# A change to a kernel

A Trainium2 kernel in raw Bass. Each change is traced through the code before it is run; then its result is given, and at the end why.

## The inputs

From the reference program:

~~~python
D_MODEL = 1024
BATCH = 1
SEQ = 512
DEPTH = 2
N_A = DEPTH // 2
N_B = DEPTH - N_A
H_A = 4
DK_A = D_MODEL // H_A
DV_A = 2 * DK_A
WIDTH_A = H_A * DV_A
CHUNK = 128
ROPE_BASE_A = 10000.0
H_B = 16
QK_NOPE = 128
QK_ROPE = 64
V_HEAD = 128
Q_LORA = 768
KV_LORA = 512
WIDTH_B = H_B * V_HEAD
Q_BLOCK = 128
ROPE_BASE_B = 10000.0
IN_A = H_A * DK_A * 2 + WIDTH_A + WIDTH_A
IN_B = Q_LORA + WIDTH_B
DEEPNORM_ALPHA = (2.0 * DEPTH) ** 0.25
DEEPNORM_BETA = (8.0 * DEPTH) ** -0.25
DEPTH_2 = 1
MIX_WIDTH = D_MODEL
POOL_WIDTH = MIX_WIDTH // 2
POOL_WINDOWS = (2, 4, 8, 16)
N_POOL_GROUPS = len(POOL_WINDOWS)
POOL_GROUP = POOL_WIDTH // N_POOL_GROUPS
NA_WIDTH = MIX_WIDTH - POOL_WIDTH
NA_HEAD_DIM = 64
NA_HEADS = NA_WIDTH // NA_HEAD_DIM
GRID_W = 64
WIN_ROWS = 8
WIN_COLS = 16
COL_BLOCK = 16
COL_BAND = 2 * WIN_COLS
N_COL_BLOCKS = GRID_W // COL_BLOCK
D_FF = 4 * D_MODEL
IN_WIDTH = POOL_WIDTH + 3 * NA_WIDTH
EPS = 1e-6
_drawn_inputs = setup_inputs
def setup_inputs(seed=0):
    out = dict(first_inputs(seed))
    for name, value in second_inputs(seed + 1).items():
        if name != "x":
            out[name + "_2"] = value
    return out
def setup_inputs(seed=0):
    import zlib
    import numpy as np
    out = dict(_drawn_inputs(seed))
    spreads = {}
    factors = {'b_q_norm': 8.0,
     'kv_norm': 8.0,
     'norm_mix_g_2': 4.723,
     'norm_mlp_g_2': 3.364,
     'final_g_2': 2.868}
    for name, (base, spread) in spreads.items():
        noise = np.random.default_rng([zlib.crc32(name.encode()), seed]).standard_normal(out[name].shape)
        drawn = base * np.exp(spread * noise) if base else spread * noise
        out[name] = __import__('jax').numpy.asarray(drawn.astype(out[name].dtype))
    for name, factor in factors.items():
        out[name] = (out[name] * factor).astype(out[name].dtype)
    return out
~~~

## The kernel

This version passes the check below. Parts that the changes do not touch are left out, as marked.

~~~python
from contextlib import ExitStack
import numpy as np
import concourse.bass as bass
from concourse import mybir
F32 = mybir.dt.float32
F32R = mybir.dt.float32r
BF16 = mybir.dt.bfloat16
ALU = mybir.AluOpType
ACT = mybir.ActivationFunctionType
AX = mybir.AxisListType.X
P = 128
SEQ = 512
DM = 1024
TT = SEQ // P
KX = DM // P
# ... lines 16 to 19 left out
HA, DKA, DVA = 4, 256, 512
VT = DVA // P
HB, NOPE, ROPE, VH = 16, 128, 64, 128
QLORA, KVLORA = 768, 512
KQ, KC = QLORA // P, KVLORA // P
PAIRS = HB // 2
SCALE_B = float(NOPE + ROPE) ** -0.5
# ... lines 27 to 33 left out
SCALE_N = float(DHN) ** -0.5
BAND_START = [min(max(j * BLK - 8, 0), GRID - BAND) for j in range(NBLK)]
BIAS_W = BAND + 16
DFF = 4 * DM
KF = DFF // P
# ... lines 39 to 44 stand in the diff
M0 = B0 + 5
BO = M0 + 3 * PAIRS
L0 = BO + 8
WO = L0 + 8
UP = WO + 4
DN = UP + 16
PANELS = DN + 16
APART = (B0, L0, UP)
# ... lines 53 to 61 left out
        self.eng, self.sem, self.n, self.i, self.per = eng, sem, 0, 0, 0
# ... lines 63 to 72 left out
def program(nc, t, out):
    with ExitStack() as ctx:
        def sb(name, shape, dt=F32, where=ctx):
            return where.enter_context(nc.sbuf_tensor(name, shape, dt))
# ... lines 77 to 79 left out
        def sem(name):
            return ctx.enter_context(nc.semaphore(name))
        bank = [ctx.enter_context(nc.psum_tensor(f"bank{i}", [P, 512], F32)) for i in range(8)]
# ... lines 83 to 95 left out
        xhi = sb("xhi", [P, KX, SEQ], F32R)
        xlo = sb("xlo", [P, KX, SEQ], F32R)
        xres = sb("xres", [P, TT, DM])
        grow = sb("grow", [P, DM])
        ident = sb("ident", [P, P])
# ... lines 101 to 124 left out
        with ExitStack() as h:
# ... lines 126 to 131 left out
            kr_hi = sb("kr_hi", [P, SEQ], F32R, h)
            kr_lo = sb("kr_lo", [P, 2, SEQ], F32R, h)
            rope_b = sb("rope_b", [P, 2, SEQ], F32, h)
            mask = sb("mask", [P, SEQ], F32, h)
            rtmp = grow[:, :].rearrange("p (a n) -> p a n", a=2)
# ... lines 137 to 145 stand in the diff
                qr = sb("qr", [P, 2, SEQ], F32R, g)
                kn_hi = sb("kn_hi", [P, 2, SEQ], F32R, g)
                kn_lo = sb("kn_lo", [P, 2, SEQ], F32R, g)
                vb_hi = sb("vb_hi", [P, TT, 2 * VH], F32R, g)
# ... lines 150 to 204 left out
        w_lo = sem("w_lo")
        f_hi = sem("f_hi")
        f_lo = sem("f_lo")
        half_done = sem("half_done")
        aux = {n: sem(f"ld_{n}") for n in ("x", "const", "decay", "kr", "rows", "rows2", "ropeb", "bias",
# ... lines 210 to 249 left out
        b_w = sem("b_w")
        b_wl = sem("b_wl")
# ... lines 252 to 259 left out
        b_clo = sem("b_clo")
        b_ql = sem("b_ql")
        b_qss = sem("b_qss")
        b_qms = sem("b_qms")
        b_qsd = sem("b_qsd")
        b_qrs = sem("b_qrs")
        b_qtok = sem("b_qtok")
        b_qtl = sem("b_qtl")
# ... lines 268 to 273 stand in the diff
        b_krlo = sem("b_krlo")
        m_q = sem("m_q")
        m_qr32 = sem("m_qr32")
        m_qhi = sem("m_qhi")
        m_qlo = sem("m_qlo")
# ... lines 279 to 336 left out
        def parts(p):
            if p in APART:
                return whi_a, wlo_a
            i = (p + sum(p > b for b in APART)) % 2
            return whi[i], wlo[i]
        def split_dots(pe, dst, a_hi, a_lo, b_hi, b_lo, start, stop):
            pe.matmul(dst, a_hi, b_hi, start=start, stop=False)
            pe.matmul(dst, a_hi, b_lo, start=False, stop=False)
            return pe.matmul(dst, a_lo, b_hi, start=False, stop=stop)
        block = ctx.enter_context(nc.Block())
        @block.sync
        def _(sp):
            def load(p, width=PAN, n=0):
                if p >= 2:
                    sp.wait_ge(w_lo, 2 * n + 2 * (p - 1))
                sp.dma_start(stage[p % 2][:, 0:width],
                             t["w"][bass.ds(n + p, 1), :, 0:width].rearrange("a p n -> (a p) n")
                             ).then_inc(landed[p % 2], 16)
            for c in range(4):
                r = slice(c * 512, (c + 1) * 512)
                sp.dma_start(stage[0][:, r], t["w"][0, :, r]).then_inc(first[c] if c < 3 else landed[0], 16)
            load(1)
            sp.dma_start(rope_a[:, :, :], t["rope_a"]).then_inc(aux["const"], 16)
            sp.dma_start(ident[:, :], t["ident"]).then_inc(aux["const"], 16)
            sp.dma_start(cols[:, :], t["cols"]).then_inc(aux["const"], 16)
# ... lines 362 to 368 stand in the diff
                    sp.dma_start(t["o_spill"][bass.ds(2 * pair + e, 1), :, :].rearrange("a p n -> (a p) n"),
                                 gt[:, e, :]).then_inc(m_st[e], 16)
            for j in range(6):
                load(M0 + j, PANEL if j % 3 == 0 else PAN)
            with sp.Fori(1, PAIRS // 2) as i:
                for s in range(2):
                    load(M0 + 3 * s, PANEL, 6 * i)
                    store(2 * i + (s - 2))
                    load(M0 + 3 * s + 1, PAN, 6 * i)
                    load(M0 + 3 * s + 2, PAN, 6 * i)
            load(BO)
            store(PAIRS - 2)
            load(BO + 1)
            sp.wait_ge(m_kv, 4 * PAIRS)
            for c4 in range(4):
                if c4 == 3:
                    load(BO + 2)
# ... lines 386 to 390 left out
            with sp.Fori(0, (L0 + 2 - BO) // 2) as i:
                for j in range(2):
                    load(BO + 3 + j, PAN, 2 * i)
            load(L0 + 5)
# ... lines 395 to 407 left out
            load(L0 + 6)
            load(L0 + 7)
            band(2)
            band(3)
            for p in range(WO, UP):
                load(p)
            with sp.Fori(0, (PANELS - UP) // 2) as i:
                for j in range(2):
                    load(UP + j, PAN, 2 * i)
# ... lines 417 to 423 left out
        def _(pool):
            def split_lo(p, width=PAN, n=0):
                for s in range(2):
                    pool.wait_ge(w_hi, 2 * n + (2 * p + s + 1))
                    r = slice(s * width // 2, (s + 1) * width // 2)
                    hi, lo = parts(p)
                    pool.tensor_tensor(lo[:, r], stage[p % 2][:, r], hi[:, r].bitcast(F32), ALU.subtract
                                       ).then_inc(w_lo, 1)
            for c in range(4):
                r = slice(c * 512, (c + 1) * 512)
                pool.wait_ge(f_hi, c + 1)
                pool.tensor_tensor(wlo[0][:, r], stage[0][:, r], whi[0][:, r].bitcast(F32), ALU.subtract
                                   ).then_inc(w_lo if c >= 2 else f_lo, 1)
            split_lo(1)
            with pool.Fori(1, AO // 2) as i:
                for j in range(2):
                    split_lo(j, PAN, 2 * i)
            split_lo(AO)
# ... lines 442 to 444 left out
                    pool.wait_ge(a_o, 4 * HA)
                pool.tensor_tensor(ar_lo[:, kk, :], oT[:, kk, :], ar_hi[:, kk, :].bitcast(F32), ALU.subtract
                                   ).then_inc(ar_l, 1)
            split_lo(AO + 1)
# ... lines 449 to 456 stand in the diff
            with pool.Fori(0, (L0 - BO) // 2) as i:
                for j in range(2):
                    split_lo(BO + j, PAN, 2 * i)
            for p in range(L0, L0 + 6):
                split_lo(p)
            def quarter(p, s):
                (hi, lo), r = parts(p), slice(s * PAN // 4, (s + 1) * PAN // 4)
                pool.wait_ge(w_hi, 2 * p + s // 2 + 1)
                last = pool.tensor_tensor(lo[:, r], stage[p % 2][:, r], hi[:, r].bitcast(F32), ALU.subtract)
                if s % 2:
                    last.then_inc(w_lo, 1)
# ... lines 468 to 488 left out
            split_lo(WO + 1)
            for p in range(WO + 2, UP + 1):
                split_lo(p)
            with pool.Fori(0, (PANELS - UP - 2) // 2) as i:
                for j in range(2):
                    split_lo(UP + 1 + j, PAN, 2 * i)
            split_lo(PANELS - 1)
        @block.tensor
        def _(pe):
            def panel(p, nk):
                return [w[:, 0:PANEL // nk * nk if nk == KQ else PAN].rearrange("p (k n) -> p k n", k=nk)
                        for w in parts(p)]
            def need(p, n, nk, k):
                if k in (0, nk // 2):
                    pe.wait_ge(w_lo, 2 * n + (2 * p + 1 + (k > 0)))
            def tiles(p, n, nk, parts, moving, lo, hi, before, signal):
                wh, wl = panel(p, nk)
                for m in range(lo, hi):
                    before(m)
                    for k in range(nk):
                        if m == lo:
                            need(p, n, nk, k)
                        c = slice(m * P, (m + 1) * P)
                        last = split_dots(pe, parts[m][:, :], wh[:, k, c], wl[:, k, c],
                                          moving[0][:, k, :], moving[1][:, k, :], k == 0, k == nk - 1)
                    last.then_inc(signal, 1)
            def token_tiles(p, n, nk, k0, dst, start, stop, before, signal):
                wh, wl = panel(p, nk)
                for q in range(TT):
                    before(q)
                    for k in range(nk):
                        if q == 0:
                            need(p, n, nk, k)
                        r = slice(q * P, (q + 1) * P)
                        last = split_dots(pe, dst(q), xhi[:, k0 + k, r], xlo[:, k0 + k, r],
                                          wh[:, k, :], wl[:, k, :], start and k == 0, stop and k == nk - 1)
                    if stop:
                        last.then_inc(signal, 1)
                if not stop:
                    last.then_inc(half_done, 1)
            def nothing(_):
                pass
            def turn_x(src, ready, count, q):
                pe.wait_ge(ready, count + q + 1)
                for k in range(KX):
                    last = pe.transpose(bank[2 * q + k // 4][:, k % 4 * P:k % 4 * P + P],
                                        src[:, q, k * P:(k + 1) * P], ident[:, :])
                    if k % 4 == 3:
                        last.then_inc(xt_t, 1)
            def first_product(src, ready, count, round_, p, signal, turned):
                def half(c, q, k0=0, k1=4):
                    wh, wl = panel(p + c, 4)
                    pe.wait_ge(xt_lo, KX * round_ + 2 * q + c + 1)
                    for k in range(k0, k1):
                        if q == 0:
                            need(p + c, 0, 4, k)
                        r = slice(q * P, (q + 1) * P)
                        last = split_dots(pe, bank[2 * q][:, :], xhi[:, 4 * c + k, r], xlo[:, 4 * c + k, r],
                                          wh[:, k, :], wl[:, k, :], c == 0 and k == 0, c == 1 and k == 3)
# ... lines 548 to 563 left out
                half(0, 3).then_inc(half_done, 1)
                half(1, 2, 2, 4).then_inc(signal, 1)
                half(1, 3).then_inc(signal, 1)
            def project_out(p0, nk, hi, lo, a0, free=None, turn=None, order=range(TT)):
                def half(n, j, first):
                    wh, wl = panel(p0 + j, 2)
                    for b in range(2):
# ... lines 571 to 573 left out
                        for q in order if first and b == 0 else range(TT):
                            if first and b == 0 and free:
                                free(q)
                            for c in range(2):
                                w = slice(c * 512, c * 512 + 512)
                                r = slice(q * P, (q + 1) * P)
                                last = split_dots(pe, bank[2 * q + c][:, :], hi[:, kk % 4, r], lo[:, kk % 4, r],
                                                  wh[:, b, w], wl[:, b, w], first and kk == 0, False)
                    last.then_inc(half_done, 1)
# ... lines 583 to 587 left out
                for q, j in LAST:
# ... lines 589 to 591 left out
                    wh, wl = panel(p, 2)
                    for kk, c in ((0, 0), (0, 1), (1, 0), (1, 1)) if q == 0 else ((0, 0), (1, 0), (0, 1), (1, 1)):
# ... lines 594 to 596 left out
                        w = slice(c * 512, c * 512 + 512)
                        r = slice(q * P, (q + 1) * P)
                        last = split_dots(pe, bank[2 * q + c][:, :], hi[:, 2 * j + kk, r], lo[:, 2 * j + kk, r],
                                          wh[:, kk, w], wl[:, kk, w], False, j == 1 and kk == 1)
                        if j == 1 and kk == 1:
                            last.then_inc(y_done, 1)
                    if (q, j) == (3, 0):
                        last.then_inc(half_done, 1)
            A, B, E, O = bank[0:4], bank[4:8], bank[0::2], bank[1::2]
# ... lines 606 to 608 left out
            def rest(h, n):
                token_tiles(A0 + 2, n, 4, 0, lambda q: A[q][:, :], True, False,
                            lambda q: pe.wait_ge(a_gt, 4 * h + (q + 1)), a_v)
                token_tiles(A0 + 3, n, 4, 4, lambda q: A[q][:, :], False, True, nothing, a_v)
                pe.wait_ge(a_qklo, 4 * h + 4)
                for kt in range(TT):
                    for d in range(2):
                        r = slice(kt * P, (kt + 1) * P)
                        last = split_dots(pe, B[kt][:, 0:SEQ - kt * P], qk_hi[:, 2 + d, r], qk_lo[:, 2 + d, r],
                                          qk_hi[:, d, kt * P:], qk_lo[:, d, kt * P:], d == 0, d == 1)
                    last.then_inc(a_s, 1)
                tiles(A0 + 4, n, KX, A, (xhi, xlo), 0, 2, lambda m: pe.wait_ge(a_vlo, 4 * h + (m + 1)), a_g)
                pe.wait_ge(a_vlo, 4 * h + 4)
                for q in range(TT):
                    pe.wait_ge(a_slo, 4 * h + (q + 1))
                    for kt in range(q + 1):
                        r = slice(KT_AT[kt] + (q - kt) * P, KT_AT[kt] + (q - kt + 1) * P)
                        last = split_dots(pe, B[q][:, :], s_hi[:, r], s_lo[:, r], v_hi[:, kt, :], v_lo[:, kt, :],
                                          kt == 0, kt == q)
                    last.then_inc(a_o, 1)
                tiles(A0 + 5, n, KX, A[2:], (xhi, xlo), 0, 2, nothing, a_g)
                pe.wait_ge(aux["const"], 48)
                pe.wait_ge(a_on, 4 * h + 4)
                for j in range(VT):
                    for q in range(TT):
                        last = pe.transpose(B[j][:, q * P:(q + 1) * P], work[:, q, j * P:(j + 1) * P], ident[:, :])
                    last.then_inc(a_t, 1)
            wh, wl = panel(A0, KX)
            for k in range(KX):
                c = k // 2
                f = [slice(m * P, (m + 1) * P) for m in range(2)]
                pe.wait_ge(f_hi, c + 1)
                pe.wait_ge(xt_hi, k + 1)
                for m in range(2):
                    pe.matmul(B[m][:, :], wh[:, k, f[m]], xhi[:, k, :], start=k == 0, stop=False)
                pe.wait_ge(xt_lo, k + 1)
                for m in range(2):
                    pe.matmul(B[m][:, :], wh[:, k, f[m]], xlo[:, k, :], start=False, stop=False)
                pe.wait_ge(w_lo if c >= 2 else f_lo, c - 1 if c >= 2 else c + 1)
                for m in range(2):
                    last = pe.matmul(B[m][:, :], wl[:, k, f[m]], xhi[:, k, :], start=False, stop=k == KX - 1)
                    if k == KX - 1:
                        last.then_inc(a_qk, 1)
            tiles(A0 + 1, 0, KX, B[2:], (xhi, xlo), 0, 2, nothing, a_qk)
            rest(0, 0)
            with pe.Fori(1, HA) as h:
                n = 6 * h
                tiles(A0, n, KX, B, (xhi, xlo), 0, 2, lambda m: pe.wait_ge(a_ot, 4 * h + (m + 1)), a_qk)
                tiles(A0 + 1, n, KX, B[2:], (xhi, xlo), 0, 2, lambda m: pe.wait_ge(a_ot, 4 * h + (m + 3)),
                      a_qk)
                rest(h, n)
# ... lines 660 to 662 left out
            first_product(xres, n_x, 0, 1, B0, b_c, 2)
            token_tiles(B0 + 2, 0, 4, 0, lambda q: O[q][:, :], True, False, nothing, b_ql)
            pe.wait_ge(b_ctok, TT)
            for j in range(KC):
                for q in range(TT):
# ... lines 668 to 689 stand in the diff
                for s in range(2):
                    n = 6 * it
                    p = M0 + 3 * s
                    def c(per, k):
# ... lines 694 to 699 left out
                    wh, wl = panel(p + 1, KC)
                    for q in range(TT):
                        for k in range(KC):
                            r = slice(q * P, (q + 1) * P)
                            last = split_dots(pe, bank[2 + q // 2][:, q % 2 * 256:q % 2 * 256 + 256],
                                              c_hi[:, k, r], c_lo[:, k, r], wh[:, k, 256:512], wl[:, k, 256:512],
# ... lines 706 to 708 left out
                    def score(e, q, i):
                        w = (q + 1) * P
                        r = slice(q * P, w)
# ... lines 712 to 721 left out
                    def turn(e, i):
# ... lines 723 to 728 left out
                        last = pe.transpose(dst[min(kt, 2)][:, at:at + P], prob[:, src:src + P], ident[:, :])
                        if i in (3, 6, 9):
                            last.then_inc(m_t, 1)
                    def attend(e, dst):
                        for kt in range(TT):
                            if kt < 3:
                                pe.wait_ge(m_ptlo, c(6, 3 * e + kt + 1))
                            r = slice(KT_AT[kt], KT_AT[kt] + SEQ - kt * P)
                            last = split_dots(pe, dst[:, kt * P:], vb_hi[:, kt, e * VH:(e + 1) * VH],
# ... lines 738 to 740 left out
                    def gate_product(m, i):
                        wh, wl = panel(p + 2, KX)
                        k, f = i // 3, slice(m * P, (m + 1) * P)
                        if m == 0 and i % 3 == 0:
                            need(p + 2, n, KX, k)
                        left, right = ((wh, xhi), (wh, xlo), (wl, xhi))[i % 3]
# ... lines 747 to 778 left out
            def mix(g):
# ... lines 780 to 785 left out
                split_dots(pe, bank[(2, 3, 0, 2)[g]][:, :], wp_hi[:, g, :], wp_lo[:, g, :], pool_hi[:, :], pool_lo[:, :],
                           True, True).then_inc(l_mix, 1)
            def feature(p, m, i, signal):
                k = i // 3
                wh, wl = panel(p, KX)
                if m == 0 and i % 3 == 0:
                    need(p, 0, KX, k)
                left, right = ((wh, xhi), (wh, xlo), (wl, xhi))[i % 3]
# ... lines 794 to 814 left out
            def mixed(kk, b):
                wh, wl = panel(WO + kk // 2, 2)
                q, c = b // 2, b % 2
                r, w = slice(q * P, (q + 1) * P), slice(c * 512, c * 512 + 512)
                hi, lo = (xhi, xlo) if kk < 4 else (cr_hi, cr_lo)
                return split_dots(pe, bank[b][:, :], hi[:, kk % 4, r], lo[:, kk % 4, r], wh[:, kk % 2, w],
                                  wl[:, kk % 2, w], kk == 0, kk == KX - 1)
# ... lines 822 to 907 left out
            for b in (0, 1, 2, 3, 4, 5, 6, 7):
                if b == 2:
# ... lines 910 to 912 left out
                    last.then_inc(half_done, 1)
# ... lines 914 to 918 left out
            last.then_inc(half_done, 1)
            for q, j in LAST:
# ... lines 921 to 929 left out
                if (q, j) == (3, 0):
                    last.then_inc(half_done, 1)
            for s in range(2):
                pe.wait_ge(xt_lo, 3 * KX + 4 * (s + 1))
                r = slice(256 * s, 256 * s + 256)
                for m in range(3):
# ... lines 936 to 938 left out
                    wh, wl = panel(UP + m // 2, KX)
# ... lines 940 to 955 left out
        def _(act):
            def split_hi(p, used=None, count=0, width=PAN, n=0):
                act.wait_ge(landed[p % 2], 8 * n + 16 * (p // 2 + 1))
                if used is not None:
                    act.wait_ge(used, count)
                for s in range(2):
                    r = slice(s * width // 2, (s + 1) * width // 2)
                    act.activation(parts(p)[0][:, r], stage[p % 2][:, r], ACT.Copy).then_inc(w_hi, 1)
            def copy(dst, src, signal, scale=1.0):
                act.activation(dst, src, ACT.Copy, scale=scale).then_inc(signal, 1)
            def first_tiles(src, hi, k0=0, count=4):
                for kk in range(k0, k0 + count):
                    copy(hi[:, kk, :], src[:, kk, :], ar_h)
            def project_out(p0, nk, src, hi, done, ready=None):
# ... lines 970 to 972 left out
                def half(j, n, k):
                    split_hi(p0 + j, half_done, n + (done + j - 1), PAN, n)
                    for b in range(2):
                        copy(hi[:, (2 * j + b) % 4, :], src[:, bass.ds(k + (2 * j + b), 1), :].rearrange(
# ... lines 977 to 980 left out
            def norms(y0, ln=None, rms=None, squares_to=None, scratch=None, round_=None, next_panel=None, done=0):
# ... lines 982 to 995 left out
                def transposed(q):
                    for c in range(2):
                        act.wait_ge(xt_t, KX * (round_ - 1) + 2 * q + c + 1)
                        copy(xhi[:, 4 * c:4 * c + 4, q * P:(q + 1) * P],
                             bank[2 * q + c][:, :].rearrange("p (k n) -> p k n", k=4), xt_hi)
                split_hi(next_panel)
                if ln is None:
# ... lines 1003 to 1007 left out
                    split_hi(next_panel + 1, half_done, done)
# ... lines 1009 to 1011 left out
                elif rms is None:
# ... lines 1013 to 1015 left out
                    split_hi(next_panel + 1, half_done, done)
# ... lines 1017 to 1021 left out
                else:
# ... lines 1023 to 1027 left out
                    split_hi(next_panel + 1, half_done, done)
# ... lines 1029 to 1038 left out
            for c in range(4):
                r = slice(c * 512, (c + 1) * 512)
                act.wait_ge(first[c] if c < 3 else landed[0], 16)
                copy(whi[0][:, r], stage[0][:, r], f_hi)
                act.wait_ge(xt_ld[c], 16)
                for k in (2 * c, 2 * c + 1):
                    copy(xhi[:, k, :], xt_view[:, k, :], xt_hi)
# ... lines 1046 to 1048 left out
            act.dma_start(xres[:, :, :], t["x"]).then_inc(aux["x"], 16)
            A, B, E, O = bank[0:4], bank[4:8], bank[0::2], bank[1::2]
            def head(h, last=False):
                n = 6 * h
                split_hi(A0 + 1, a_g, 4 * h + 4, PAN, n)
                act.wait_ge(a_dec, 4 * h + 4)
                act.dma_start(decay[:, :], t["decay"][bass.ds(h, 1), :, :].rearrange("a p n -> (a p) n")
                              ).then_inc(aux["decay"], 16)
                for m in range(4):
                    if m % 2 == 0:
                        split_hi(A0 + 2 + m // 2, a_qk, 4 * h + (m + 2), PAN, n)
                    act.wait_ge(a_q32, 4 * h + (m + 1))
                    copy(qk_hi[:, m, :], work[:, m % 2 * 2, :], a_qkhi)
                split_hi(A0 + 4, half_done, h + 1, PAN, n)
                for q in range(TT):
                    act.wait_ge(a_v, 4 * h + (q + 1))
                    copy(v_hi[:, q, :], A[q][:, :], a_vhi)
                split_hi(A0 + 5, a_v, 4 * h + 4, PAN, n)
                for kt in range(TT):
                    act.wait_ge(a_dec, 4 * h + (kt + 5))
                    copy(s_hi[:, KT_AT[kt]:KT_AT[kt] + SEQ - kt * P], work[:, kt, 0:SEQ - kt * P], a_shi)
# ... lines 1070 to 1074 left out
                split_hi(A0 + 6, a_g, 4 * h + 6, PAN, n)
# ... lines 1076 to 1087 left out
            def outputs(k):
                if k == HA * VT - 4:
                    act.wait_ge(a_ot, 4 * HA + 4)
                elif k == 4:
                    act.dma_start(rows[:, :, :], t["ln"][0]).then_inc(aux["rows"], 16)
                    split_hi(AO + 1, a_g, 4 * HA + 4)
            project_out(AO, HA * VT, oT, ar_hi, HA, outputs)
# ... lines 1095 to 1106 stand in the diff
                               ).then_inc(b_css, 1)
            act.wait_ge(b_cms, 1)
            act.activation(small[:, 1, 0:TT], small[:, 0, 0:TT], ACT.Sqrt).then_inc(b_csd, 1)
            act.wait_ge(b_crs, 1)
            for q in range(TT):
                copy(c_tok[:, q, :], E[q][:, :], b_ctok, small[:, 2, q:q + 1])
            split_hi(B0 + 3, b_c, TT)
# ... lines 1114 to 1120 stand in the diff
                               ).then_inc(b_qss, 1)
            split_hi(M0, b_ql, TT, PANEL)
            for q in range(TT):
                act.wait_ge(b_ql, TT + q + 1)
                act.activation(q_tok[:, q, 512:768], E[q][:, 0:256], ACT.Square, accum_out=small[:, 3, q:q + 1]
# ... lines 1126 to 1129 left out
                copy(q_tok[:, q, 0:512], O[q][:, :], b_qtok, small[:, 2, 4 + q:5 + q])
            for j in range(KQ):
                act.wait_ge(b_qt, j + 1)
                copy(ql_hi[:, j, :], bank[j][:, :], b_qhi, cols[:, COL_QG + j:COL_QG + j + 1])
            act.wait_ge(b_kr32, 1)
            copy(kr_hi[:, :], rtmp[:, 0, :], b_krhi)
            def pairs(it, last=False):
                for s in range(2):
                    n = 6 * it
                    p = M0 + 3 * s
                    def c(per, k):
                        return 2 * per * it + (per * s + k)
                    split_hi(p + 1, m_g, c(2, 2), PAN, n)
                    act.wait_ge(m_q, c(3, 2))
                    copy(qn_hi[:, 0, :], bank[4][:, :], m_qhi)
                    act.wait_ge(m_qr32, c(1, 1))
                    for e in range(2):
                        f = slice(ROPE * e, ROPE * e + ROPE)
                        copy(qr[f, e, :], rtmp[f, 0, :], m_qhi)
                    act.wait_ge(m_q, c(3, 3))
                    copy(qn_hi[:, 1, :], bank[5][:, :], m_qhi)
                    split_hi(p + 2, m_q, c(3, 3), PAN, n)
                    for m in range(2):
                        act.wait_ge(m_kv, c(4, m + 1))
                        copy(kn_hi[:, m, :], bank[m][:, :], m_kvhi)
                    for m in range(2):
                        act.wait_ge(m_kv, c(4, m + 3))
                        copy(vb_hi[:, 2 * m:2 * m + 2, :].rearrange("p t n -> p (t n)"), bank[2 + m][:, :], m_kvhi)
# ... lines 1158 to 1165 left out
                    def turned(e, b):
                        w = (512, 384, 384)[b]
                        act.wait_ge(m_t, c(6, 3 * e + b + 1))
                        copy(pt_hi[:, (0, 512, 896)[b]:(0, 512, 896)[b] + w], bank[1 + e + b][:, 0:w], m_pthi)
# ... lines 1170 to 1174 left out
                    split_hi(p + 3, m_kv, c(4, 4), PANEL, n)
# ... lines 1176 to 1190 left out
            def outputs_b(k):
                if k == 4:
                    split_hi(BO + 1, m_g, 2 * PAIRS + 2)
                    act.wait_ge(m_og, 2 * PAIRS + 2)
                    act.dma_start(rows2[:, :, :], t["ln"][1]).then_inc(aux["rows2"], 16)
                    act.dma_start(grow[:, :], t["grow"][0]).then_inc(aux["grow"], 16)
                    act.dma_start(bias[:, :, :, :], t["bias"]).then_inc(aux["bias"], 16)
                    act.dma_start(edge[:, :, :], t["edge"]).then_inc(aux["edge"], 16)
# ... lines 1199 to 1203 left out
            act.dma_start(grow[:, :], t["grow"][1]).then_inc(aux["grow"], 16)
            act.dma_start(wp[:, :, :], t["wp"]).then_inc(aux["wp"], 16)
            act.dma_start(mixT[:, 0:2, :], t["static"]).then_inc(aux["static"], 16)
            split_hi(L0 + 2, y_done, 4 * TT)
            act.wait_ge(aux["wp"], 16)
            for q in range(TT):
                act.wait_ge(l_v, q + 1)
                copy(v_tok[:, q, :], E[q][:, :], l_vt)
            act.wait_ge(half_done, HA + 17)
            copy(wp_hi[:, :, :], wp[:, :, :], l_w)
            split_hi(L0 + 3, l_v, TT)
            act.wait_ge(l_vt, TT)
            act.dma_start(t["v_spill"].rearrange("(t p) n -> p t n", p=P), v_tok[:, :, :]).then_inc(vst, 16)
            def static(b):
                act.wait_ge(aux["static"], 16)
                for e in range(2):
                    other = slice(DHN * (1 - e), DHN * (1 - e) + DHN)
                    for a in range(2):
                        copy(nz[b][other, 1 + 2 * a, e, :], mixT[other, a, :], l_mk)
            def band_hi(hp):
# ... lines 1224 to 1227 left out
                copy(nv_hi[:, b, :, :], nv[:, b, :, :], l_bhi)
            def padded(g):
                act.wait_ge(l_u, g + 1)
                copy(upad[g][:, PAD:PAD + SEQ], bank[(1, 3, 0, 1)[g]][:, :], l_up)
            def pooled_hi(g):
# ... lines 1233 to 1235 left out
                copy(pool_hi[:, :], win[:, 0, 0:SEQ], l_phi)
            def mixed(g):
                act.wait_ge(l_mk, 8)
                act.wait_ge(l_mix, g + 1)
                copy(mixT[:, g, :], bank[(2, 3, 0, 2)[g]][:, :], l_mo, cols[:, COL_PS + g:COL_PS + g + 1])
            def queries(hp):
                z = nz[hp % 2]
                act.wait_ge(l_q, 2 * hp + 1)
                for e in range(2):
                    f = slice(DHN * e, DHN * e + DHN)
                    copy(by_block(z[f, 0, e, :]), from_rows(bank[0][f, :]), l_qhi)
            def keys(hp):
                z = nz[hp % 2]
                act.wait_ge(l_q, 2 * hp + 2)
                for e in range(2):
                    f = slice(DHN * e, DHN * e + DHN)
                    copy(z[f, 2, e, :], bank[1][f, :], l_qhi, SCALE_N)
# ... lines 1253 to 1273 left out
            for i in range(NS + 3):
# ... lines 1275 to 1304 left out
                if i in (12, 13):
# ... lines 1306 to 1308 left out
                    act.activation(parts(WO)[0][:, r], stage[w][:, r], ACT.Copy).then_inc(w_hi, 1)
# ... lines 1310 to 1341 left out
            act.dma_start(grow[:, :], t["grow"][2]).then_inc(aux["grow"], 16)
# ... lines 1343 to 1381 left out
        def _(dve):
            own = Own(dve, dv)
            def lo_of(dst, src, hi, signal):
                dve.tensor_tensor(dst, src, hi.bitcast(F32), ALU.subtract).then_inc(signal, 1)
# ... lines 1386 to 1398 left out
            def norms(y0, ln=None, rms=None, gb=None, centred=None, result=None, round_=None):
# ... lines 1400 to 1434 left out
                def transposed(q):
                    for c in range(2):
                        dve.wait_ge(xt_hi, KX * round_ + 2 * q + c + 1)
                        lo_of(xlo[:, 4 * c:4 * c + 4, q * P:(q + 1) * P],
                              bank[2 * q + c][:, :].rearrange("p (k n) -> p k n", k=4),
                              xhi[:, 4 * c:4 * c + 4, q * P:(q + 1) * P], xt_lo)
# ... lines 1441 to 1504 left out
            for k in range(KX):
                dve.wait_ge(xt_hi, k + 1)
                lo_of(xlo[:, k, :], xt_view[:, k, :], xhi[:, k, :], xt_lo)
            A, B, E, O = bank[0:4], bank[4:8], bank[0::2], bank[1::2]
            dve.wait_ge(aux["const"], 48)
            cos, sin = rope_a[:, 0, :], rope_a[:, 1, :]
            with dve.Fori(0, HA) as h:
                own.enter(h, 17)
                for a in range(2):
# ... lines 1514 to 1524 left out
                    for m in range(2):
                        dve.wait_ge(a_qkhi, 4 * h + (2 * a + m + 1))
                        lo_of(qk_lo[:, 2 * a + m, :], work[:, 2 * m, :], qk_hi[:, 2 * a + m, :], a_qklo)
                for q in range(TT):
                    dve.wait_ge(a_vhi, 4 * h + (q + 1))
                    lo_of(v_lo[:, q, :], A[q][:, :], v_hi[:, q, :], a_vlo)
                dve.wait_ge(aux["decay"], 16 * h + 16)
# ... lines 1532 to 1536 left out
                for kt in range(TT):
                    w = SEQ - kt * P
                    dve.wait_ge(a_shi, 4 * h + (kt + 1))
                    lo_of(s_lo[:, KT_AT[kt]:KT_AT[kt] + w], work[:, kt, 0:w], s_hi[:, KT_AT[kt]:KT_AT[kt] + w], a_slo)
# ... lines 1541 to 1571 left out
                gated(2)
                gated(3)
            own.leave(HA)
            project_out(HA * VT, oT, ar_hi, ar_lo, 0)
            dve.wait_ge(aux["rows"], 16)
# ... lines 1577 to 1583 stand in the diff
            dve.wait_ge(b_csd, 1)
            dve.reciprocal(small[:, 2, 0:TT], small[:, 1, 0:TT]).then_inc(b_crs, 1)
            dve.wait_ge(aux["ropeb"], 16)
            def rotate(src, signal):
                own.mark(dve.tensor_tensor(rtmp[:, 0, :], src, rope_b[:, 0, :], ALU.mult))
                for g in range(4):
                    a, b = 32 * g, 32 * (g ^ 1)
                    own.mark(dve.tensor_tensor(rtmp[b:b + 32, 1, :], src[a:a + 32, :], rope_b[a:a + 32, 1, :],
                                               ALU.mult))
                own.settle()
                dve.tensor_tensor(rtmp[:, 0, :], rtmp[:, 0, :], rtmp[:, 1, :], ALU.add).then_inc(signal, 1)
            for j in range(KC):
# ... lines 1596 to 1601 stand in the diff
                own.settle()
                dve.tensor_scalar(small[:, 0, 4 + q:5 + q], small[:, 0, 4 + q:5 + q], 1.0 / QLORA, RMS_EPS, ALU.mult,
                                  ALU.add).then_inc(b_qms, 1)
                dve.wait_ge(b_qsd, q + 1)
                dve.reciprocal(small[:, 2, 4 + q:5 + q], small[:, 1, 4 + q:5 + q]).then_inc(b_qrs, 1)
                dve.wait_ge(b_qrs, q + 1)
                dve.tensor_scalar(q_tok[:, q, 512:768], E[q][:, 0:256], small[:, 2, 4 + q:5 + q], None, ALU.mult
                                  ).then_inc(b_qtl, 1)
            for j in range(KQ):
                dve.wait_ge(b_qhi, j + 1)
# ... lines 1612 to 1615 left out
            for e in range(2):
                f, other = (slice(ROPE * x, ROPE * x + ROPE) for x in (e, 1 - e))
                lo_of(kr_lo[f, e, :], rtmp[f, 0, :], kr_hi[f, :], b_krlo)
                dve.memset(kr_lo[other, e, :].bitcast(F32), 0.0).then_inc(b_krlo, 1)
            dve.wait_ge(b_krlo, 4)
            def pairs(it, last=False):
                for s in range(2):
# ... lines 1623 to 1627 left out
                    lo_of(qn_lo[:, 0, :], bank[4][:, :], qn_hi[:, 0, :], m_qlo)
                    for e in range(2):
                        f, other = (slice(ROPE * x, ROPE * x + ROPE) for x in (e, 1 - e))
                        dve.wait_ge(m_qhi, c(4, e + 2))
                        lo_of(qr[other, e, :], rtmp[f, 0, :], qr[f, e, :], m_qlo)
                    dve.wait_ge(m_qhi, c(4, 4))
                    lo_of(qn_lo[:, 1, :], bank[5][:, :], qn_hi[:, 1, :], m_qlo)
                    for m in range(2):
                        dve.wait_ge(m_kvhi, c(4, m + 1))
                        lo_of(kn_lo[:, m, :], bank[m][:, :], kn_hi[:, m, :], m_kvlo)
                    for m in range(2):
                        dve.wait_ge(m_kvhi, c(4, m + 3))
                        lo_of(vb_lo[:, 2 * m:2 * m + 2, :].rearrange("p t n -> p (t n)"), bank[2 + m][:, :],
# ... lines 1641 to 1657 left out
                    def turned(e, b):
                        r = slice((0, 512, 896)[b], (512, 896, 1280)[b])
                        dve.wait_ge(m_pthi, c(6, 3 * e + b + 1))
                        lo_of(pt_lo[:, r], bank[1 + e + b][:, 0:r.stop - r.start], pt_hi[:, r], m_ptlo)
# ... lines 1662 to 1689 left out
            dve.wait_ge(aux["rows2"], 16)
            dve.wait_ge(aux["grow"], 16)
            norms(TT, ln=1, rms=0, gb=rows2, centred=h_tok, result=h_tok, round_=2)
            dve.wait_ge(l_w, 1)
            lo_of(wp_lo[:, :, :], wp[:, :, :], wp_hi[:, :, :], l_wl)
# ... lines 1695 to 1698 left out
            dve.wait_ge(aux["edge"], 16)
# ... lines 1700 to 1723 left out
            def pooled_lo(g):
                dve.wait_ge(l_phi, g + 1)
                lo_of(pool_lo[:, :], win[:, 0, 0:SEQ], pool_hi[:, :], l_plo)
            def queries(hp):
                z = nz[hp % 2]
                for e in range(2):
                    f, other = (slice(DHN * x, DHN * x + DHN) for x in (e, 1 - e))
                    dve.wait_ge(l_qhi, 4 * hp + e + 1)
                    lo_of(by_block(z[other, 0, e, :]), from_rows(bank[0][f, :]), by_block(z[f, 0, e, :]), l_qlo)
                    dve.tensor_copy(z[f, 1, e, :], z[f, 0, e, :].bitcast(F32)).then_inc(l_dup, 1)
            def keys(hp):
                z = nz[hp % 2]
                for e in range(2):
                    f, other = (slice(DHN * x, DHN * x + DHN) for x in (e, 1 - e))
# ... lines 1738 to 1747 left out
            def turned(m):
# ... lines 1749 to 1751 left out
                lo_of(npt_lo[:, m % 2, :], bank[6 + m % 2][:, :], npt_hi[:, m % 2, :], e_tlo)
            def mixed_lo(kk):
                dve.wait_ge(ar_h, HA * VT + HB + kk + 1)
                lo, hi = ((xlo, xhi) if kk < 4 else (cr_lo, cr_hi))
                lo_of(lo[:, kk % 4, :], mixed_in[kk], hi[:, kk % 4, :], ar_l)
# ... lines 1757 to 1763 left out
            dve.wait_ge(aux["bias"], 16)
# ... lines 1765 to 1806 left out
            dve.wait_ge(aux["grow"], 32)
# ... lines 1808 to 1821 left out
            dve.wait_ge(aux["grow"], 48)
            def gather(q, c):
                w = slice(c * 512, (c + 1) * 512)
# ... lines 1825 to 1848 left out
def panels(w, nk, width):
    k, n = w.shape
    x = w.reshape(k // (nk * P), nk, P, n // width, width).transpose(3, 0, 2, 1, 4)
    return x.reshape(-1, P, nk * width)
def kernel(**inputs):
    import concourse.bacc as bacc
    from concourse.bass_utils import run_bass_kernel_spmd
    f = {k: np.asarray(v) for k, v in inputs.items()}
    a_in, b_in, n_in = f["a_w_in"][0], f["b_w_in"][0], f["w_in_2"][0]
    groups = []
    for h in range(HA):
        q, k = a_in[:, h * DKA:(h + 1) * DKA], a_in[:, (HA + h) * DKA:(HA + h + 1) * DKA]
        v = a_in[:, 2 * HA * DKA + h * DVA:2 * HA * DKA + (h + 1) * DVA]
# ... lines 1862 to 1869 stand in the diff
        a, b = 2 * n, 2 * n + 1
        groups += [panels(np.concatenate([uq[:, a, :NOPE], uq[:, b, :NOPE], uq[:, a, NOPE:], uq[:, b, NOPE:]], 1),
                          KQ, 384),
                   panels(np.concatenate([up[:, a, :NOPE], up[:, b, :NOPE], up[:, a, NOPE:], up[:, b, NOPE:]], 1),
                          KC, 512),
                   panels(b_in[:, QLORA + n * 256:QLORA + (n + 1) * 256], KX, 256)]
    groups += [panels(f["b_w_out"][0], 2, DM)]
    groups += [panels(n_in[:, 1536:2048], 4, 512), panels(n_in[:, :256], KX, 256)]
    groups += [panels(np.concatenate([n_in[:, a + P * n:a + P * n + P] for a in (512, 1024)], 1), KX, 256)
               for n in range(HN // 2)]
    groups += [panels(n_in[:, 256:512], KX, 256)]
    rows = f["w_out_2"][0].reshape(KX, P, DM)[[0, 1, 4, 5, 6, 7, 2, 3]].reshape(DM, DM)
    groups += [panels(rows, 2, DM), panels(f["w_up_2"][0], KX, 256), panels(f["w_down_2"][0], 2, DM)]
    w = np.zeros((PANELS, P, PANEL), np.float32)
# ... lines 1884 to 1888 left out
    def column(v):
        return v.reshape(-1, P).T
    x = f["x"].reshape(SEQ, DM)
    a = {"w": w, "x": x.reshape(TT, P, DM).transpose(1, 0, 2), "xT": x.T.reshape(KX, P, SEQ).transpose(1, 0, 2)}
    a["cols"] = np.concatenate([column(f["kv_norm"]), column(f["b_q_norm"][0]), column(f["pool_scale_2"][0])], 1)
# ... lines 1894 to 1901 stand in the diff
    for r in range(ROWS):
        for c in range(BLK):
            strip[r, c] = rpb[:, 7 - r:7 - r + ROWS, 15 - c:15 - c + BIAS_W]
    a["bias"] = strip.reshape(P, HN, ROWS, BIAS_W)
    def angles(half):
        inv = np.float32(10000.0) ** (-np.arange(half, dtype=np.float32) / np.float32(half))
        return (inv[:, None] * np.arange(SEQ, dtype=np.float32)[None, :]).astype(np.float64)
    ang = angles(DKA // 2)
    a["rope_a"] = np.stack([np.cos(ang), np.sin(ang)], 1)
    ang = np.tile(angles(ROPE // 2), (4, 1))
    sign = np.where(np.arange(P) % ROPE < ROPE // 2, 1.0, -1.0)[:, None]
    a["rope_b"] = np.stack([np.cos(ang), np.sin(ang) * sign], 1)
    dist = np.arange(SEQ)[None, :] - np.arange(P)[:, None]
    log_gamma = np.log1p(-np.exp2(-5.0 - np.arange(HA)))
    a["decay"] = np.where(dist >= 0, np.exp(np.maximum(dist, 0)[None] * log_gamma[:, None, None]), 0.0) * DKA ** -0.5
    a["ident"] = np.eye(P)
    a["mask"] = np.where(np.arange(SEQ)[None, :] - 3 * P > np.arange(P)[:, None], MASKED, 0.0)
    col = np.arange(GRID)
    c0 = np.clip(col - 8, 0, GRID - BLK)[:, None]
    inside = (col[None, :] >= c0) & (col[None, :] < c0 + BLK)
    allowed = np.tile(np.where(inside, 0.0, MASKED), (1, ROWS))
    column_of = np.repeat(np.eye(GRID).reshape(GRID, NBLK, 1, BLK), ROWS, 2).reshape(GRID, SEQ)
    a["static"] = np.tile(np.stack([column_of, allowed], 1), (2, 1, 1))
    tok = np.arange(SEQ)
    edge = np.zeros((4, 2 * PAD))
    for g, wd in enumerate(WINDOWS):
        count = np.clip(tok - wd // 2 + wd, 0, SEQ) - np.clip(tok - wd // 2, 0, SEQ)
        ratio = wd / count
        edge[g] = np.concatenate([ratio[:PAD], ratio[-PAD:]])
    a["edge"] = np.broadcast_to(edge, (P, 4, 2 * PAD))
    nc = bacc.Bacc("TRN2", target_bir_lowering=False, num_devices=1, dynamic_dma_scratch_size=128)
    arrays, t = {}, {}
    for name, v in a.items():
        v = np.ascontiguousarray(v, dtype=np.float32)
# ... lines 1936 to 1942 left out
    return r.results[0]["out_0"].reshape(1, SEQ, DM)
~~~

## The check

Each version is built for the chip and then run in the instruction-level simulator with its race detector on. The run must end, and the outputs must be finite and agree with the reference within bounds. A version can fail by a data race, a semaphore race, a deadlock, NaN or inf, wrong values, a read of memory that it has not written, or a refusal by the build. The simulator fills memory that was never written with NaN and refuses most reads of bytes that still belong to an earlier tile.

## Change 1, to the kernel above

~~~diff
--- before.py
+++ after.py
@@ -39,6 +39,8 @@
 PAD = 8
 PANEL = 2304
 PAN = 2048
+QK_REST = 320
+PAN_R = (KX - 1) * QK_REST
 A0 = 0
 AO = A0 + 6 * HA
 B0 = AO + 8
@@ -137,9 +139,10 @@
             with ExitStack() as g:
                 c_tok = sb("c_tok", [P, TT, KVLORA], F32, g)
                 q_tok = sb("q_tok", [P, TT, QLORA], F32, g)
-                wkr = sb("wkr", [P, KX, P], F32, g)
-                wkr_hi = sb("wkr_hi", [P, KX, P], F32R, g)
-                wkr_lo = sb("wkr_lo", [P, KX, P], F32R, g)
+                k_tok = sb("k_tok", [P, TT, P], F32, g)
+                wkr = sb("wkr", [P, QK_REST], F32, g)
+                wkr_hi = sb("wkr_hi", [P, QK_REST], F32R, g)
+                wkr_lo = sb("wkr_lo", [P, QK_REST], F32R, g)
             with ExitStack() as g:
                 qn_hi = sb("qn_hi", [P, 2, SEQ], F32R, g)
                 qn_lo = sb("qn_lo", [P, 2, SEQ], F32R, g)
@@ -268,6 +271,7 @@
         b_qt = sem("b_qt")
         b_qhi = sem("b_qhi")
         b_qlo = sem("b_qlo")
+        b_ktok = sem("b_ktok")
         b_kr = sem("b_kr")
         b_kr32 = sem("b_kr32")
         b_krhi = sem("b_krhi")
@@ -362,7 +366,7 @@
             with sp.Fori(0, (M0 - 3) // 2) as i:
                 for j in range(2):
                     load(2 + j, PAN, 2 * i)
-            load(M0 - 1)
+            load(M0 - 1, PAN_R)
             def store(pair):
                 for e in range(2):
                     sp.wait_ge(m_og, 2 * pair + (e + 3))
@@ -449,8 +453,9 @@
             with pool.Fori(0, (B0 - AO - 2) // 2) as i:
                 for j in range(2):
                     split_lo(AO + 2 + j, PAN, 2 * i)
-            for p in range(B0, M0):
+            for p in range(B0, M0 - 1):
                 split_lo(p)
+            split_lo(M0 - 1, PAN_R)
             with pool.Fori(0, PAIRS // 2) as i:
                 for j in range(6):
                     split_lo(M0 + j, PANEL if j % 3 == 0 else PAN, 6 * i)
@@ -668,22 +673,32 @@
                     last = pe.transpose(E[j][:, q * P:(q + 1) * P], c_tok[:, q, j * P:(j + 1) * P], ident[:, :])
                 last.then_inc(b_ct, 1)
             token_tiles(B0 + 3, 0, 4, 4, lambda q: O[q][:, :], False, True, nothing, b_ql)
-            token_tiles(B0 + 4, 0, KX, 0, lambda q: E[q][:, 0:256], True, True,
-                        lambda q: pe.wait_ge(b_clo, q + 1), b_ql)
+            for q in range(TT):
+                pe.wait_ge(b_clo, q + 1)
+                r = slice(q * P, (q + 1) * P)
+                for k in range(KX):
+                    if q == 0 and k in (0, 3):
+                        pe.wait_ge(w_lo, 2 * (M0 - 1) + 1 + (k > 0))
+                    if q == 0 and k == KX - 1:
+                        pe.wait_ge(b_wl, 1)
+                    wh, wl = ([w[:, k * QK_REST:(k + 1) * QK_REST] for w in parts(M0 - 1)] if k < KX - 1 else
+                              [wkr_hi[:, :], wkr_lo[:, :]])
+                    last = split_dots(pe, E[q][:, 0:QK_REST], xhi[:, k, r], xlo[:, k, r], wh, wl, k == 0, k == KX - 1)
+                last.then_inc(b_ql, 1)
             pe.wait_ge(b_qtok, 3)
             pe.wait_ge(b_qtl, 3)
+            pe.wait_ge(b_ktok, 2 * 3)
             for q in range(TT):
                 if q == TT - 1:
                     pe.wait_ge(b_qtok, TT)
                     pe.wait_ge(b_qtl, TT)
+                    pe.wait_ge(b_ktok, 2 * TT)
                 for j in range(KQ):
                     last = pe.transpose(bank[j][:, q * P:(q + 1) * P], q_tok[:, q, j * P:(j + 1) * P], ident[:, :])
                     if q == TT - 1:
                         last.then_inc(b_qt, 1)
-            pe.wait_ge(b_wl, 1)
-            for k in range(KX):
-                last = split_dots(pe, bank[7][:, :], wkr_hi[:, k, :], wkr_lo[:, k, :], xhi[:, k, :], xlo[:, k, :],
-                                  k == 0, k == KX - 1)
+            for q in range(TT):
+                last = pe.transpose(bank[7][:, q * P:(q + 1) * P], k_tok[:, q, :], ident[:, :])
             last.then_inc(b_kr, 1)
             pe.wait_ge(b_qlo, KQ)
             with pe.Fori(0, PAIRS // 2) as it:
@@ -1095,12 +1110,12 @@
             norms(0, ln=0, scratch=gate[:, :, :].rearrange("p (t a) n -> p t (a n)", a=2), round_=1, next_panel=B0,
                   done=HA + 7)
             act.wait_ge(n_x, TT)
-            act.dma_start(wkr[:, :, :], t["wkr"]).then_inc(aux["kr"], 16)
+            act.dma_start(wkr[:, :], t["wkr"]).then_inc(aux["kr"], 16)
             act.dma_start(mask[:, :], t["mask"]).then_inc(aux["kr"], 16)
             act.dma_start(rope_b[:, :, :], t["rope_b"]).then_inc(aux["ropeb"], 16)
             split_hi(B0 + 2, y_done, 2 * TT)
             act.wait_ge(aux["kr"], 32)
-            copy(wkr_hi[:, :, :], wkr[:, :, :], b_w)
+            copy(wkr_hi[:, :], wkr[:, :], b_w)
             for q in range(TT):
                 act.wait_ge(b_c, q + 1)
                 act.activation(c_tok[:, q, :], E[q][:, :], ACT.Square, accum_out=small[:, 3, q:q + 1]
@@ -1114,7 +1129,7 @@
             for j in range(KC):
                 act.wait_ge(b_ct, j + 1)
                 copy(c_hi[:, j, :], E[j][:, :], b_chi, cols[:, COL_CG + j:COL_CG + j + 1])
-            split_hi(B0 + 4, half_done, HA + 9)
+            split_hi(B0 + 4, half_done, HA + 9, PAN_R)
             for q in range(TT):
                 act.wait_ge(b_ql, q + 1)
                 act.activation(q_tok[:, q, 0:512], O[q][:, :], ACT.Square, accum_out=small[:, 3, 4 + q:5 + q]
@@ -1577,7 +1592,7 @@
             dve.wait_ge(aux["x"], 16)
             norms(0, ln=0, gb=rows, centred=oT[:, 0:8, :].rearrange("p (t a) n -> p t (a n)", a=2), round_=1)
             dve.wait_ge(b_w, 1)
-            lo_of(wkr_lo[:, :, :], wkr[:, :, :], wkr_hi[:, :, :], b_wl)
+            lo_of(wkr_lo[:, :], wkr[:, :], wkr_hi[:, :], b_wl)
             dve.wait_ge(b_css, TT)
             dve.tensor_scalar(small[:, 0, 0:TT], small[:, 3, 0:TT], 1.0 / KVLORA, RMS_EPS, ALU.mult, ALU.add
                               ).then_inc(b_cms, 1)
@@ -1596,6 +1611,9 @@
                 dve.wait_ge(b_chi, j + 1)
                 lo_scaled(c_lo[:, j, :], E[j][:, :], cols[:, COL_CG + j:COL_CG + j + 1], c_hi[:, j, :], b_clo)
             for q in range(TT):
+                dve.wait_ge(b_ql, TT + q + 1)
+                for e in range(2):
+                    dve.tensor_copy(k_tok[:, q, e * ROPE:(e + 1) * ROPE], E[q][:, 256:QK_REST]).then_inc(b_ktok, 1)
                 dve.wait_ge(b_qss, TT + q + 1)
                 own.mark(dve.tensor_tensor(small[:, 0, 4 + q:5 + q], small[:, 3, 4 + q:5 + q], small[:, 3, q:q + 1],
                                            ALU.add))
@@ -1862,8 +1880,10 @@
         g = a_in[:, 2 * HA * DKA + HA * DVA + h * DVA:2 * HA * DKA + HA * DVA + (h + 1) * DVA]
         groups += [panels(q, KX, 256), panels(k, KX, 256), panels(v, 4, 512), panels(g, KX, 256)]
     groups += [panels(f["a_w_out"][0], 2, DM)]
+    rest = np.concatenate([b_in[:, 512:QLORA], f["kv_w_down"][:, KVLORA:]], 1)
+    rest = rest.reshape(KX, P, QK_REST).transpose(1, 0, 2)
     groups += [panels(f["kv_w_down"][:, :KVLORA], 4, 512), panels(b_in[:, :512], 4, 512),
-               panels(b_in[:, 512:QLORA], KX, 256)]
+               rest[:, 0:KX - 1, :].reshape(1, P, PAN_R)]
     uq = f["b_w_uq"][0].reshape(QLORA, HB, NOPE + ROPE)
     up = f["kv_w_up"].reshape(KVLORA, HB, NOPE + VH)
     for n in range(PAIRS):
@@ -1894,8 +1914,7 @@
     a["ln"] = np.broadcast_to(np.stack([f["ln_g"], f["ln_b"]], 1)[:, None], (2, P, 2, DM))
     a["grow"] = np.broadcast_to(np.stack([f["norm_mix_g_2"][0], f["norm_mlp_g_2"][0], f["final_g_2"]])[:, None],
                                 (3, P, DM))
-    kr = f["kv_w_down"][:, KVLORA:]
-    a["wkr"] = np.concatenate([kr, kr], 1).reshape(KX, P, P).transpose(1, 0, 2)
+    a["wkr"] = rest[:, KX - 1, :]
     a["wp"] = f["w_pool_2"][0].transpose(1, 0, 2)
     rpb = np.pad(f["rpb_2"][0], ((0, 0), (0, 0), (16, 16)))
     strip = np.zeros((ROWS, BLK, HN, ROWS, BIAS_W), np.float32)
~~~

### Trace

**Step 1. Inventory, in diff order.**
- Constants: QK_REST = 320, PAN_R = 7·320 = 2240.
- SBUF: `k_tok` [P,4,128] is new; `wkr`, `wkr_hi`, `wkr_lo` shrink from [P,8,128] to [P,320].
- Semaphore `b_ktok` is new.
- SP: panel M0-1 loads 2240 columns.
- Pool: `split_lo(M0 - 1, PAN_R)` leaves the range loop.
- PE: the `token_tiles` call for B0+4 becomes an explicit loop into `E[q][:, 0:320]`; `b_ktok` waits are added; the `wkr` product into bank 7 becomes four transposes of `k_tok`.
- ACT: the `wkr` DMA and copy change shape; `split_hi(B0 + 4, ...)` gets width PAN_R.
- DVE: `wkr_lo` changes shape; two copies per q go from `E[q][:, 256:320]` to `k_tok`.
- Host: `rest` is packed, seven blocks into the panel and the eighth into `a["wkr"]`.

**Step 2. Panel widths and indices.** AO = 24, B0 = 32, M0 = 37, so M0-1 = 36. Its stage is stage[0]; `parts(36)` gives i = (36+1)%2 = 1. Panel M0+3 = 40 also uses stage[0] and i = (40+1)%2 = 1, and loads PANEL = 2304. So 2240 fits both buffers. The SP loop covers panels 2..35, then 36. Host `rest` is [P,8,320]; its first seven blocks reshape to (1,128,2240). The filling of `w` is left out, but it already takes mixed widths. This agrees.

**Step 3. Do the half-panel waits match?** ACT and Pool split at 1120. Blocks 0, 1, 2 end at 960; block 3 spans 960..1280 and needs the second half. PE waits `2 * (M0 - 1) + 1 + (k > 0)`: 73 at k = 0, 74 at k = 3. Two increments per panel put w_lo at 72 before panel 36, then 73 and 74. Pool reaches each increment only after w_hi, so wh is covered too. At k = 7 PE waits `b_wl` ≥ 1; DVE raises it after `b_w`, which ACT raises after the DMA. Later q repeat on the same engine. The weights are ready when read.

**Step 4. Are the values right?** Columns of `rest` are 256 query columns, then 64 rotary key columns. `E[q]` therefore holds the query remainder at 0:256 and the key at 256:320. Two copies put the key in columns 0:64 and 64:128 of `k_tok`. Transposing gives bank 7 as feature by token with the key twice, which is what the former `[kr, kr]` weight gave. 320 fp32 columns fit one bank, and `start` at k = 0 begins each group. Values agree.

**Step 5. Bank reuse by PE.** E is banks 0, 2, 4, 6; O is 1, 3, 5, 7. Before writing E[q], PE waits `b_clo` ≥ q+1, which follows the ACT and DVE reads of that bank. The transposes into banks 0..5 at q = 0 wait `b_qtok` 3, `b_qtl` 3 and `b_ktok` 6; those cover all readers of E[0..2] and O[0..2]. At q = 3 the waits are 4, 4 and 8. Bank 7 is O[3], released by `b_qtok` 4. `k_tok` is complete at 8. No early overwrite by PE.

**Step 6. SBUF overlay.** The scope shrinks: +2048 bytes for `k_tok`, 12288 down to 3840 for the three `wkr` tensors. `k_tok` starts at relative byte 20480, the old start of `wkr`, and the new set ends at 26368 inside the old span. In the next scope `vb_hi` starts there too; ACT writes it after an `m_kv` count that PE reaches after the `k_tok` transposes and the `wkr` products. This is ordered.

**Step 7. Can it lock?** DVE waits `b_ql` ≥ 4+q+1 after the `b_clo` loop; PE needs only `b_clo` and weights for that. `b_ql` gets 4 from B0+3 (stop true) and 4 from the new loop. `half_done` was not raised by the old stop-true call, so no count is lost. PE waits `b_ktok` 6 only after issuing all four groups. No cycle appears in printed lines; ACT lines 1126 to 1129 are left out.

**Step 8. Who else touches E[q] when DVE copies it?** DVE now runs:
`dve.wait_ge(b_ql, TT + q + 1)`, then `dve.tensor_copy(k_tok[...], E[q][:, 256:QK_REST])` twice.
ACT runs:
`act.wait_ge(b_ql, TT + q + 1)`, then `act.activation(q_tok[:, q, 512:768], E[q][:, 0:256], ACT.Square, ...)`.
At q = 0 both wait for `b_ql` = 5, then both read bank 0, all 128 partitions. Does anything order them? The DVE wait on `b_qss`, which ACT raises after the Square, stands after the copies. ACT has no printed wait on `b_ktok`. The wait `split_hi(M0, b_ql, TT, PANEL)` orders nothing against DVE.

At q = 1 the race is on `b_ql` = 6 and bank 2. DVE has passed `b_qsd` ≥ 1, which concerns the previous row only. At q = 3 it is `b_ql` = 8 and bank 6. The pair is unordered on every trip.

The columns are disjoint and both accesses are reads, so bytes cannot be damaged in the ordinary sense. The Trainium skill, in its PSUM page, says that two engines on one bank and quadrant at once raise PSUM_COLLISION, ScalarE read against VectorE read and disjoint columns included. Before the change the DVE read of `E[q][:, 0:256]` came after `b_qss`, so that pair was ordered.

**Step 9. Is overlap likely, or only possible?** Each q costs PE 24 matmuls of 320 columns, so both readers can easily be parked on the same count and released together. If ACT is still busy with the M0 panel at q = 0, later q still pair up. The query path of the passing kernel lets ACT and DVE read one bank together only on partition halves, hence on different quadrants; that gives no licence here.

**Step 10. Remaining places.** `k_tok` is written under its own name before its transposes; fp32 in, identity and out agree. ACT's two shapes match `t["wkr"]` at [128,320]. DVE may read PSUM. The semaphore total is not printed in full; one more is small.

**Step 11. Weighing.** Weights, values, counts and overlay hold. One fault stands: the unordered same-bank reads of E[q] by ACT Square and the DVE copies, met first at q = 0 on bank 0. The forecast is a PSUM bank conflict. The doubt is whether the detector counts read against read; if it does not, the version should pass.

Verdict before the run: it fails with a data race (chance of passing: 42 in 100).

### Result

The version failed with a data race.

~~~text
PsumBankConflict: PSUM bank conflict (core 0): Activation READ(bank0) and the earlier DVE READ(bank0) both use PSUM bank 0, partitions 0-31, and nothing orders them: the earlier instruction is DVE instruction #268 and engine Activation is only synchronized with DVE instructions through #263.
Prior Instruction I-6733 : DVE TensorCopy out=[dt.float32@k_tok_set+64:[[512, 128], [1, 64]]] in=[dt.float32@bank0_set+256:[[512, 128], [1, 64]]]  update:S[b_ktok]++1
Current Instruction I-5360 : ACT Activation wait:S[b_ql]>=5 out=[dt.float32@q_tok_set+512:[[3072, 128], [1, 256]], dt.float32@small_set+24:[[32, 128], [1, 1]]] in=[dt.float32@bank0_set:[[512, 128], [1, 256]], 0, 1, 0] func=ActivationFunctionType.Square  update:S[b_qss]++1
~~~

## Trying a fix

Step 8 found this fault: DVE #268, the copy from bank0 columns 256 on, and ACT's Square waiting b_ql>=5 are its q = 0 pair; ACT is synchronized only through DVE #263. A repair must put both copies behind b_qss, as the older DVE read of E[q] already is.

~~~diff
--- before.py
+++ after.py
@@ -1612,8 +1612,7 @@
                 lo_scaled(c_lo[:, j, :], E[j][:, :], cols[:, COL_CG + j:COL_CG + j + 1], c_hi[:, j, :], b_clo)
             for q in range(TT):
-                dve.wait_ge(b_ql, TT + q + 1)
+                dve.wait_ge(b_qss, TT + q + 1)
                 for e in range(2):
                     dve.tensor_copy(k_tok[:, q, e * ROPE:(e + 1) * ROPE], E[q][:, 256:QK_REST]).then_inc(b_ktok, 1)
-                dve.wait_ge(b_qss, TT + q + 1)
                 own.mark(dve.tensor_tensor(small[:, 0, 4 + q:5 + q], small[:, 3, 4 + q:5 + q], small[:, 3, q:q + 1],
                                            ALU.add))
~~~

ACT raises b_qss to TT + q + 1 on completing its Square of E[q], itself behind b_ql, so the copies follow both the PE writes and the ACT read. Counts of b_ktok and all SBUF sizes stay the same. No wait leads from the Square back to these copies of the same row. ACT lines 1126 to 1129 are left out but likely touch only O[q] and small. The remaining risk is a fault hidden behind the first. Chance of passing: 89 in 100.

The patched version passed the check.

The run confirms that both copies behind the `b_qss` wait satisfy the checker; the patched version was not run on a chip. The patch cures the fault by ordering the pair itself. It gives up the overlap of the copies with the Square of the same row. In its place, with the copies left before the `b_qss` wait, an ACT wait for `b_ktok` at 2q + 2 before that Square could also order the pair, so the word "must" in the try is too strong. The forecast's remark on ACT lines 1126 to 1129 was a guess at left-out lines.

## Why change 1 failed

The rule comes from the check's message and from the Trainium skill's PSUM page: two engines may not use one bank and quadrant unordered, even for two reads of disjoint columns. Before the change, the wait on `b_qss` held DVE's read of `E[q]` behind the Square. On a chip, overlapping reads would do harm: the page measured a ScalarE read against a VectorE read raising PSUM_COLLISION, with colliding readers mostly getting wrong data.

The trace in hindsight. Step 8 decided it. One inference there is false for the chip: "both accesses are reads, so bytes cannot be damaged in the ordinary sense". The PSUM page reports wrong data in colliding readers, so `k_tok` or the sum of squares could be wrong; the next sentence of the step, which names PSUM_COLLISION but not the wrong data, half repairs this.

Recounted and holding: 72, 73 and 74 on `w_lo`, the split at 1120, `k_tok` at 20480 with the new set ending at 26368, and 24 matmuls per q. Step 7 rested partly on left-out ACT lines, step 2 on the left-out filling of `w`.

The first result settles step 11's doubt: the checker counts a read against a read. The patched version's pass shows that the check finds no further fault behind this one.

To carry over. When a change adds an engine's access to a PSUM bank and quadrant that another engine also uses, check that a semaphore orders the two, reads against reads included. A shared wait on the producer's count does not by itself order two readers, even on disjoint columns.
